# A change to a kernel

A Trainium2 kernel in raw Bass for eight cores. Each change is traced through the code before it is run; then its result is given, and at the end why.

## The inputs

From the reference program:

~~~python
D_MODEL = 1024
BATCH = 1
SEQ = 512
DEPTH = 1
N_META = 16
D_RNN = D_MODEL
N_RNN_BLOCKS = 4
RNN_BLOCK = D_RNN // N_RNN_BLOCKS
CONV_WIDTH = 4
LRU_C = 8.0
POOL_WINDOWS = (2, 4, 8, 16)
N_POOL_GROUPS = len(POOL_WINDOWS)
D_POOL = D_MODEL // 2
POOL_GROUP = D_POOL // N_POOL_GROUPS
N_BRANCH = 2
D_IN_PROJ = 2 * D_RNN + D_POOL + N_BRANCH * D_MODEL
PEER_HEADS = 8
PEER_NKEYS = 128
N_EXPERTS = PEER_NKEYS * PEER_NKEYS
PEER_DK = 256
PEER_HALF = PEER_DK // 2
PEER_TOPK = 16
PEER_TOKENS_PER_STEP = 256
ALPHA = (2.0 * DEPTH) ** 0.25
BETA = (8.0 * DEPTH) ** -0.25
LN_EPS = 1e-5
kernel_name = "hybrid_rglru_pool_peer_deepnorm"
_drawn_inputs = setup_inputs
def setup_inputs(seed: int = 0) -> dict:
    key = jax.random.key(seed)
    ks = jax.random.split(key, 26)
    f32 = jnp.float32
    nrm = lambda k, shape, scale: jax.random.normal(k, shape, f32) * scale
    L = DEPTH
    u_a = jax.random.uniform(ks[11], (L, D_RNN), f32, minval=0.9, maxval=0.999)
    a_base = u_a ** (1.0 / LRU_C)
    return {
        "x": nrm(ks[0], (BATCH, SEQ, D_MODEL), 1.0),
        "meta": nrm(ks[1], (N_META, D_MODEL), 1.0),
        "ln_in_g": 1.0 + nrm(ks[2], (D_MODEL,), 0.02),
        "ln_in_b": nrm(ks[3], (D_MODEL,), 0.02),
        "w_in": nrm(ks[4], (L, D_MODEL, D_IN_PROJ), D_MODEL ** -0.5),
        "conv_w": nrm(ks[5], (L, CONV_WIDTH, D_RNN), CONV_WIDTH ** -0.5),
        "conv_b": nrm(ks[6], (L, D_RNN), 0.01),
        "w_rg": nrm(ks[7], (L, N_RNN_BLOCKS, RNN_BLOCK, RNN_BLOCK), RNN_BLOCK ** -0.5),
        "b_rg": nrm(ks[8], (L, N_RNN_BLOCKS, RNN_BLOCK), 0.01),
        "w_ig": nrm(ks[9], (L, N_RNN_BLOCKS, RNN_BLOCK, RNN_BLOCK), RNN_BLOCK ** -0.5),
        "b_ig": nrm(ks[10], (L, N_RNN_BLOCKS, RNN_BLOCK), 0.01),
        "lru_L": jnp.log(a_base) - jnp.log1p(-a_base),
        "w_proj_a": nrm(ks[12], (L, D_RNN, D_MODEL), D_RNN ** -0.5),
        "pool_w": nrm(ks[13], (L, N_POOL_GROUPS, POOL_GROUP, POOL_GROUP), POOL_GROUP ** -0.5),
        "pool_scale": 1.0 + nrm(ks[14], (L, D_POOL), 0.02),
        "w_proj_b": nrm(ks[15], (L, D_POOL, D_MODEL), D_POOL ** -0.5),
        "w_out": nrm(ks[16], (L, D_MODEL, D_MODEL), BETA * D_MODEL ** -0.5),
        "ln1_g": 1.0 + nrm(ks[17], (L, D_MODEL), 0.02),
        "ln1_b": nrm(ks[18], (L, D_MODEL), 0.02),
        "w_q": nrm(ks[19], (L, D_MODEL, PEER_HEADS * PEER_DK), D_MODEL ** -0.5),
        "sub_keys": nrm(ks[20], (L, PEER_HEADS, 2, PEER_NKEYS, PEER_HALF), PEER_HALF ** -0.5),
        "expert_u": nrm(ks[21], (L, N_EXPERTS, D_MODEL), D_MODEL ** -0.5),
        "expert_v": nrm(ks[22], (L, N_EXPERTS, D_MODEL), BETA),
        "ln2_g": 1.0 + nrm(ks[23], (L, D_MODEL), 0.02),
        "ln2_b": nrm(ks[24], (L, D_MODEL), 0.02),
    }
def setup_inputs(seed=0):
    import zlib
    import numpy as np
    out = dict(_drawn_inputs(seed))
    spreads = {}
    factors = {'b_rg': 46.517, 'b_ig': 35.107, 'pool_scale': 3.332, 'ln2_g': 8.487, 'ln2_b': 8.286}
    for name, (base, spread) in spreads.items():
        noise = np.random.default_rng([zlib.crc32(name.encode()), seed]).standard_normal(out[name].shape)
        drawn = base * np.exp(spread * noise) if base else spread * noise
        out[name] = __import__('jax').numpy.asarray(drawn.astype(out[name].dtype))
    for name, factor in factors.items():
        out[name] = (out[name] * factor).astype(out[name].dtype)
    return out
~~~

## The kernel

This version passes the check below. Parts that the changes do not touch are left out, as marked.

~~~python
from contextlib import ExitStack
import concourse.bass as bass
from concourse import mybir
F32 = mybir.dt.float32
F32R = mybir.dt.float32r
U32 = mybir.dt.uint32
ALU = mybir.AluOpType
ACT = mybir.ActivationFunctionType
AX_X = mybir.AxisListType.X
CORES = 8
P = 128
D = 1024
HD = D // 2
META = 16
N = 512
OWN = N // CORES
SEQ = META + N
C = D // P
# ... lines 19 to 21 left out
PW = OWN + 16
HEADS = 8
KEYS = 128
# ... lines 25 to 31 left out
TILES = ((SEQ - OWN, OWN), (0, P), (P, P), (2 * P, P), (3 * P, SEQ - OWN - 3 * P))
NT = len(TILES)
OWN_TILE = 0
SPREAD_TILE = 1
SPLIT_ORDER = (1, 2, 0, 3, 4)
SPAN = (slice(0, 2 * P), slice(2 * P, SEQ))
X_UNITS = [(0, 0), (1, 0), (0, 1), (1, 1)] + [(c, half) for c in range(2, C) for half in range(2)]
X_AT = {unit: u for u, unit in enumerate(X_UNITS)}
CW, CB, BR, BI, LL, PSC, GIN, BIN, MASK = 0, 32, 40, 48, 56, 64, 68, 76, 84
RESETS = N // OWN - 1
NPAR = MASK + RESETS
RING = 20
BUFS = 8
LATE_BUFS = 2
QUERY_AT = (4, 13)
DUP_AT = 25
ROWS_AT = 22
PIECES = ((0, 1), (2, 3))
BATCH = OWN // 2
GROUPS = P // BATCH
GC = D // GROUPS
BATCH_SLOTS = SLOTS // 2
QUERY_ORDER = (0, 2, 4, 6, 1, 3, 5, 7)
HEAD_COLS = 2 * P
GLA_FILL = (2, 3, 5, C, C, C)
GLB_FILL = (0, 0, 0, 0, 2, C)
RETRIEVE_AT = {6 + TOPK * rd: rd + 1 for rd in range(ROUNDS - 1)}
# ... lines 59 to 61 left out
OUT_ORDER = (0, 1, 4, 5, 2, 3, 6, 7)
def logits(fill):
    return [(kind, k) for kind, ends in (("gla", GLA_FILL), ("glb", GLB_FILL))
            for k in range(ends[fill - 1] if fill else 0, ends[fill])]
STREAM = ([("gr", 0), ("gr", 1), ("rnn", 0), ("gr", 2), ("rnn", 1)] + [("gr", k) for k in range(3, C)]
# ... lines 67 to 69 left out
          + [("yb", k) for k in range(POOL_GROUPS)] + [("ya", k) for k in range(C)]
# ... lines 71 to 75 left out
RNN = [("x", 0), ("x", 1), ("x", 2), ("x", 3), ("g", 0), ("x", 4), ("x", 5), ("g", 1), ("x", 6), ("x", 7),
# ... lines 77 to 79 left out
class Steps:
    def __init__(self, eng, sem):
        self.eng, self.sem, self.n = eng, sem, 0
    def done(self, ins):
        ins.then_inc(self.sem, 1)
        self.n += 1
    def wait(self):
        self.eng.wait_ge(self.sem, self.n)
def layer(nc, xs_d, ln_d, par_d, ident_d, pair_d, sel_d, iota_d, poolw_d, wgr_d, wgl_d, wxp_d, wrnn_d,
# ... lines 89 to 95 left out
    def place(name, shape, dt, cursor=top):
        t = nc.alloc_sbuf_tensor_at(name, shape, dt, offset=cursor[0])
        cursor[0] += size(shape)
        assert cursor[0] <= nc.sbuf_usable_end, (name, cursor[0] - nc.sbuf_usable_end)
        return t
    ring = place("ring", [P, RING, D], F32)
    ident = place("ident", [P, P], F32)
# ... lines 103 to 119 left out
    mgt = gr
# ... lines 121 to 131 left out
    at_x = [r[0]]
# ... lines 133 to 139 left out
    yat = place("yat", [P, C, OWN], F32, in_chunk(0))
    tha = place("tha", [P, HD], F32, in_chunk(1))
    thb = place("thb", [P, HD], F32, in_chunk(2))
# ... lines 143 to 155 left out
        rows = TILES[t][1]
# ... lines 157 to 160 left out
        rows = TILES[t][1]
        return ht32[:, :, PW - OWN:PW] if t == OWN_TILE else h32[:, (t - 1) % 2, :, 0:rows]
    r = [region]
    wo = place("wo", [P, C, D], F32, r)
    assert r[0] <= region + 2 * C * SEQ * 4
    ln_rows = place("ln_rows", [P, 2, 2, GC], F32, r)
    pick = place("pick", [P, GROUPS, BATCH], F32, r)
    keys = place("keys", [P, 2, D], F32, r)
    masks = place("masks", [P, GROUPS, P], F32, r)
    sel4 = place("sel4", [P, BATCH], F32, r)
    gb = place("gb", [P, 2, 2, GC], F32, r)
    xn = place("xn", [P, 2, GC], F32, r)
    h1t = place("h1t", [P, 2, 2, GROUPS, BATCH], F32, r)
# ... lines 174 to 186 left out
    kk = place("kk", [P, 2, 8], F32, r)
    idx = place("idx", [P, SLOTS], U32, r)
    last_idx = place("last_idx", [P, 2, SPLIT_SLOTS], U32, r)
    last_f = place("last_f", [P, SPLIT_SLOTS], F32, r)
    ce = place("ce", [P, ROUNDS, TOPK], F32, r)
    wsum = place("wsum", [P, ROUNDS, 2], F32, r)
    wts = place("wts", [P, SLOTS], F32, r)
    z = place("z", [P, SLOTS], F32, r)
    gz = place("gz", [P, SLOTS], F32, r)
    diag = place("diag", [P, DIAGS, BATCH], F32, r)
    uv = [place(f"uv{s}", [P, 2 * D], F32, r) for s in range(BUFS - LATE_BUFS)]
    r = [region]
    h1 = place("h1", [P, 2, GC], F32, r)
    h1dup = place("h1dup", [P, 2, D], F32, r)
    junk = place("junk", [P, D], F32, r)
    final = place("final", [P, 2, GC], F32, r)
    uv += [place(f"uv{s}", [P, 2 * D], F32, r) for s in range(BUFS - LATE_BUFS, BUFS)]
    assert r[0] <= region + 4 * C * D
    with ExitStack() as ctx:
        ps = ctx.enter_context(nc.psum_tensor("ps", [P, 8, 512], F32))
        def sem(name):
            return ctx.enter_context(nc.semaphore(name))
        ring_in = [sem(f"ring_in{s}") for s in range(RING)]
        x_in = [sem(f"x_in{k}") for k in range(NT)]
        ln_in, ln1_in, keys_in, wo_in, ident_in, par_in, const_in, pool_in = (
            sem(s) for s in ("ln_in", "ln1_in", "keys_in", "wo_in", "ident_in", "par_in", "const_in", "pool_in"))
        o_done, h1dup_done, h1dup_ready = sem("o_done"), sem("h1dup_done"), sem("h1dup_ready")
        cleared, pick_ready, mask_ready = sem("cleared"), sem("pick_ready"), sem("mask_ready")
        cols_done, cols_ready, spread, gb_ready = sem("cols_done"), sem("cols_ready"), sem("spread"), sem("gb_ready")
        alpha_ready = sem("alpha_ready")
        used = sem("used")
        rnn_hi, rnn_split = sem("rnn_hi"), sem("rnn_split")
        dve_step, act_step = sem("dve_step"), sem("act_step")
        one_ready, nmean_ready = sem("one_ready"), sem("nmean_ready")
        var_ready, sd_ready, h_ready = sem("var_ready"), sem("sd_ready"), sem("h_ready")
        tr_done, rows_act, rows_dve, ht_hi_done, ht_split = (
            sem(s) for s in ("tr_done", "rows_act", "rows_dve", "ht_hi_done", "ht_split"))
        gr_ready, gelt_done, gelt_ready, th_ready = (
            sem(s) for s in ("gr_ready", "gelt_done", "gelt_ready", "th_ready"))
        lam_e, lam_ready = sem("lam_e"), sem("lam_ready")
        x_done, x_evac, conv_done, xc_hi_done, xc_split = (
            sem(s) for s in ("x_done", "x_evac", "conv_done", "xc_hi_done", "xc_split"))
        ri_done, ri_evac, gi_done, a_done, th_done, a2_done, mm_done, mult_done, ya_ready = (
            sem(s) for s in ("ri_done", "ri_evac", "gi_done", "a_done", "th_done", "a2_done", "mm_done", "mult_done",
                             "ya_ready"))
        pooled_ready, xp_ready, poolt_done, poolt_ready, mixt_done, mixt_ready = (
            sem(s) for s in ("pooled_ready", "xp_ready", "poolt_done", "poolt_ready", "mixt_done", "mixt_ready"))
        thb_ready, mrg_ready, mgt_done, mgt_act, mgt_dve = (
            sem(s) for s in ("thb_ready", "mrg_ready", "mgt_done", "mgt_act", "mgt_dve"))
        pst_ready, pst_done, nvar_ready, nsd_ready, xn_ready, h1_ready = (
            sem(s) for s in ("pst_ready", "pst_done", "nvar_ready", "nsd_ready", "xn_ready", "h1_ready"))
        h1t_done, h1t_act, h1t_dve, q_done, q_ready, qt_done, qt_ready, s_ready = (
            sem(s) for s in ("h1t_done", "h1t_act", "h1t_dve", "q_done", "q_ready", "qt_done", "qt_ready", "s_ready"))
        idx_ready, ce_ready, cexp_done = sem("idx_ready"), sem("ce_ready"), sem("cexp_done")
        uv_in = [sem(f"uv_in{s}") for s in range(BUFS)]
# ... lines 242 to 253 stand in the diff
        def ring_slot(name):
            return POS[name] % RING
        def ring_full(name):
            return ring_in[ring_slot(name)], 16 * (POS[name] // RING + 1)
        def multiplied(kind):
            return used, max(CONSUMED[name] for name in STREAM if name[0] == kind)
        def rnn_multiplied(m):
            kind, k = RNN[m]
            return (x_done, X_AT[(k, 1)] + 1) if kind == "x" else (ri_done, 8 * k + 8)
        block = ctx.enter_context(nc.Block())
        @block.sync
        def _(sp):
            def source(name):
                kind, k = name
                rows = slice(k * P, (k + 1) * P)
                if kind == "rnn":
                    return wrnn_d[k]
                if kind == "xp":
                    return wxp_d[k]
                if kind[0] == "q":
                    return wq_d[k + C * int(kind[1])]
                if kind in ("gla", "glb"):
                    return wgl_d["gla glb".split().index(kind), rows]
                return {"gr": wgr_d, "ya": wpa_d, "yb": wpb_d}[kind][rows]
            def stream(names):
                for name in names:
                    i = POS[name]
                    if i >= RING:
                        last = STREAM[i - RING]
                        sp.wait_ge(rnn_split if last[0] == "rnn" else used, CONSUMED[last])
                    sp.dma_start(ring[:, i % RING, :], source(name)).then_inc(ring_in[i % RING], 16)
# ... lines 285 to 303 left out
            for b in range(2):
                sp.wait_ge(out_ready, b + 1)
                for g in range(GROUPS if b == 0 else 2):
                    sp.dma_start(out_d[b * BATCH:(b + 1) * BATCH, g * GC:(g + 1) * GC],
                                 final[g * BATCH:(g + 1) * BATCH, b, :]).then_inc(out_stored, 16)
            sp.wait_ge(out_stored, 2 * GROUPS * 16)
        @block.gpsimd
        def _(pool):
            G = nc.gpsimd
            pool.wait_ge(x_done, len(X_UNITS))
            for k in range(C):
                G.dma_start(wo[:, k, :], wo_d[k * P:(k + 1) * P, :]).then_inc(wo_in, 16)
# ... lines 316 to 320 left out
            for g in range(GROUPS):
                G.memset(pick[g * BATCH:g * BATCH + 1, g, :], 1.0).then_inc(pick_ready, 1)
# ... lines 323 to 327 left out
            for j in range(SLOTS):
# ... lines 329 to 332 left out
                if j == BUFS - LATE_BUFS:
                    pool.wait_ge(o_done, 2)
                if j >= BUFS:
                    pool.wait_ge(v_used, j - BUFS + 1)
                if j < SLOTS - SPLIT_SLOTS:
                    G.indirect_dma_start(uv[j % BUFS][:, :], None, uv_d,
                                         bass.IndirectOffsetOnAxis(ap=idx[:, j:j + 1], axis=0))\
                        .then_inc(uv_in[j % BUFS], 16)
            rows = uv_d.rearrange("e (h d) -> (e h) d", h=2)
            for half in range(2):
                for i in range(SPLIT_SLOTS):
                    slot = (SLOTS - SPLIT_SLOTS + i) % BUFS
                    G.indirect_dma_start(uv[slot][:, half * D:(half + 1) * D], None, rows,
                                         bass.IndirectOffsetOnAxis(ap=last_idx[:, half, i:i + 1], axis=0))\
                        .then_inc(last_v_in[i] if half else uv_in[slot], 16)
        @block.tensor
        def _(pe):
            mm = nc.tensor.matmul
            def three(out, lhi, llo, rhi, rlo, start, stop):
                mm(out, lhi, rhi, start=start, stop=False)
                mm(out, lhi, rlo, start=False, stop=False)
                return mm(out, llo, rhi, start=False, stop=stop)
            def halves(bank, stationary, tile, start, stop):
                for half in range(2):
                    last = mm(ps[half * OWN:(half + 1) * OWN, bank, :], stationary,
                              tile[:, half * HD:(half + 1) * HD], start=start, stop=stop)
                return last
            def own_product(kind, ks, bank, stationary, total):
                for k in ks:
# ... lines 362 to 372 stand in the diff
                    pe.wait_ge(rows_act, t - 1)
                    pe.wait_ge(rows_dve, t - 1)
                rows = TILES[t][1]
                per = C // len(TR_BANK[t])
                for b, bank in enumerate(TR_BANK[t]):
                    for k in range(per):
                        c = b * per + k
                        w = 512 // per
                        last = nc.tensor.transpose(ps[:, bank, k * w:k * w + rows],
                                                   tile_rows(t)[:, c * P:(c + 1) * P], ident[0:rows, 0:rows])
                    last.then_inc(tr_done, 1)
            def square_transposes(banks, src, done, at=0, squares=HD // P, per_bank=2, ready=None):
                for b in range(0, squares, per_bank):
                    if ready is not None:
                        pe.wait_ge(ready, b // per_bank + 1)
                    for j in range(b, min(b + per_bank, squares)):
                        out = ps[:, banks[j // per_bank], j % per_bank * P:(j % per_bank + 1) * P]
                        last = nc.tensor.transpose(out, src[:, at + j * P:at + (j + 1) * P], ident[:, :])
                    last.then_inc(done, 1)
            def keep_warm(times, bank):
                for _ in range(times):
                    nc.tensor.transpose(ps[:, bank, 0:P], ident[:, :], ident[:, :])
            def x_unit(c, half):
                u, m = X_AT[(c, half)], RNN_AT[("x", c)]
# ... lines 397 to 399 left out
                cols = SPAN[half]
                out = ps[:, X_BANK[u % 2], 0:cols.stop - cols.start]
                for k in range(C):
# ... lines 403 to 405 left out
                    last = three(out, whi[:, m % 2, w], wlo[:, m % 2, w], ht_hi[:, k, cols], ht_lo[:, k, cols],
                                 k == 0, k == C - 1)
                last.then_inc(x_done, 1)
# ... lines 409 to 411 left out
            def gates_of(n):
# ... lines 413 to 415 left out
                for o in range(4):
                    for half in range(2):
# ... lines 418 to 420 left out
                        cols = SPAN[half]
                        for kc in range(2):
                            at = (o // 2) * 512 + kc * 256 + (o % 2) * P
                            x = (2 * n + kc) % 4
                            last = three(ps[:, RI_BANK[u % len(RI_BANK)], 0:cols.stop - cols.start],
                                         whi[:, m % 2, at:at + P], wlo[:, m % 2, at:at + P],
                                         xc_hi[:, x, cols], xc_lo[:, x, cols], kc == 0, kc == 1)
                        last.then_inc(ri_done, 1)
# ... lines 429 to 457 left out
            nc.tensor.transpose(ps[:, COLS_BANK, 0:2 * C], ln1_rows[0:2 * C, :], ident[0:2 * C, 0:2 * C]).then_inc(cols_done, 1)
            for k in range(C):
                name = ("xp", k // 2)
                if k % 2 == 0:
                    pe.wait_ge(*ring_full(name))
                for g in range(POOL_GROUPS):
# ... lines 464 to 466 left out
                    last = mm(ps[g % 2 * OWN:(g % 2 + 1) * OWN, XP_BANK, g // 2 * P:(g // 2 + 1) * P], pooled[g][:, k, :],
                              ring[:, ring_slot(name), col:col + P], start=k == 0 and g < 2, stop=k == C - 1 and g >= 2)
                if k % 2 == 1:
                    last.then_inc(used, 1)
            logits_of(2)
            pe.wait_ge(xp_ready, 1)
            square_transposes((POOLT_BANK,), xp, poolt_done, 0, POOL_GROUPS // 2)
# ... lines 474 to 478 left out
            for g in range(POOL_GROUPS):
                last = mm(ps[:, MIXT_BANK, g * OWN:(g + 1) * OWN], poolw[:, g, :], poolt[:, g, :],
                          start=True, stop=True)
            last.then_inc(mixt_done, 1)
# ... lines 483 to 488 left out
            gates_of(3)
            logits_of(5)
            pe.wait_ge(mixt_ready, POOL_GROUPS)
            own_product("yb", range(POOL_GROUPS), YB_BANK, lambda g: mixt[:, g, :], POOL_GROUPS)
            pe.wait_ge(alpha_ready, 1)
            pe.wait_ge(ri_evac, 4 * C)
            for b in range(2):
# ... lines 496 to 533 stand in the diff
                for g in range(GROUPS):
                    last = mm(ps[:, PST_BANK[n], 6 * g:6 * g + 6], masks[:, g, :], stats[:, n, 0:6], start=True, stop=True)
                last.then_inc(pst_done, 1)
            def normal_transposes(b):
                for j in range(2):
                    pe.wait_ge(xn_ready, 2 * b + j + 1)
                    nc.tensor.transpose(ps[:, H1T_BANK[b][j], 0:P], xn[:, b, j * P:(j + 1) * P], ident[:, :])\
                        .then_inc(h1t_done, 1)
            def query_product(b, n, ks=QUERY_ORDER):
                for k in ks:
                    if n == 0:
                        pe.wait_ge(*((h1t_dve, b + 1) if k % 2 else (h1t_act, GROUPS * b + k // 2 + 1)))
                    if b == 0:
                        pe.wait_ge(*ring_full((f"q{n}", k)))
                    last = grouped(Q_BANK[2 * b + n], h1t[:, b, k % 2, k // 2, :], ring[:, ring_slot((f"q{n}", k)), :],
                                   k == QUERY_ORDER[0], k == QUERY_ORDER[-1])
                if k == QUERY_ORDER[-1]:
                    last.then_inc(q_done, 1)
            def query_transposes(rd):
                pe.wait_ge(q_ready, rd + 1)
                square_transposes((QT_BANK[rd],), q[:, rd % 2, :], qt_done, 0, 2)
            def scores(rd):
                pe.wait_ge(qt_ready, rd + 1)
                pe.wait_ge(keys_in, 16)
                for p in range(2):
                    for g in range(GROUPS):
                        key, query = (2 * g + p) * KEYS, p * P + g * BATCH
                        last = mm(ps[g * BATCH:(g + 1) * BATCH, S_BANK[rd], p * KEYS:(p + 1) * KEYS],
                                  qt[:, rd % 2, query:query + BATCH], keys[:, rd % 2, key:key + KEYS], start=True, stop=True)
                last.then_inc(s_ready, 1)
            def norm_rows(n):
                for i in range(2):
                    for g in range(GROUPS):
                        last = mm(ps[g * BATCH:(g + 1) * BATCH, LN_BANK, i * GC:(i + 1) * GC], pick[:, g, :],
                                  ln_rows[:, n, i, :], start=True, stop=True)
                last.then_inc(spread, 1)
            def duplicated(b):
                for half in range(2):
                    for g in (2 * half, 2 * half + 1):
                        last = mm(ps[:, DUP_BANK[b][half], g % 2 * GC:(g % 2 + 1) * GC], masks[:, g, :], h1[:, b, :],
                                  start=True, stop=True)
                    last.then_inc(h1dup_done, 1)
            def residual(b):
                mm(ps[:, F_BANK[b], 0:GC], alpha_ident[:, :], h1[:, b, :], start=True, stop=False)
            def slot(j):
                pe.wait_ge(diag_ready, j + 1)
                if j >= SLOTS - SPLIT_SLOTS:
# ... lines 581 to 604 stand in the diff
            pe.wait_ge(ce_ready, 1)
            collected(1)
            for j in range(SLOTS):
                slot(j)
                if j == 1:
                    pe.wait_ge(h1dup_ready, 2)
                    normal_transposes(1)
# ... lines 612 to 614 left out
                for n, first in enumerate(QUERY_AT):
                    if 0 <= j - first < C:
                        query_product(1, n, QUERY_ORDER[j - first:j - first + 1])
                    if j == first + C + 1:
                        query_transposes(2 + n)
                    if j == first + C + 3:
                        pe.wait_ge(ce_ready, 1)
                        scores(2 + n)
# ... lines 623 to 636 left out
        def _(act):
            S_ = nc.scalar
            ch = Steps(act, act_step)
            S_.dma_start(ident[:, :], ident_d).then_inc(ident_in, 16)
            S_.dma_start(par[:, :], par_d).then_inc(par_in, 16)
            def deviation(t):
                rows = TILES[t][1]
                act.wait_ge(var_ready, max(t, 1))
                S_.activation(sdev[0:rows, t:t + 1], mv[0:rows, t, 1:2], ACT.Sqrt, bias=eps[0:rows, 0:1]).then_inc(sd_ready, 1)
            def row_spread(t):
# ... lines 647 to 652 left out
                S_.activation(sdev[:, t:t + 1], ssq[:, 0:1], ACT.Sqrt, bias=eps[:, 0:1], scale=1.0 / D).then_inc(sd_ready, 1)
# ... lines 654 to 662 left out
            def weight_high(m):
                act.wait_ge(*ring_full(("rnn", m)))
                if m >= 2:
                    act.wait_ge(*rnn_multiplied(m - 2))
                S_.activation(whi[:, m % 2, :], ring[:, ring_slot(("rnn", m)), :], ACT.Copy).then_inc(rnn_hi, 1)
# ... lines 668 to 674 left out
            def x_out(c, half):
                u, cols = X_AT[(c, half)], SPAN[half]
# ... lines 677 to 679 left out
                S_.activation(xrp[:, c % 2, CONV - 1 + cols.start:CONV - 1 + cols.stop],
                              ps[:, X_BANK[u % 2], 0:cols.stop - cols.start], ACT.Copy).then_inc(x_evac, 1)
# ... lines 682 to 706 left out
            act.wait_ge(*multiplied("gr"))
            S_.activation(gr[:, :], ps[:, GR_BANK, :], ACT.Gelu_apprx_tanh).then_inc(gr_ready, 1)
            ch.done(S_.activation(lam[:, 0, :], par[:, LL:LL + C], ACT.Abs))
            ch.wait()
            S_.activation(lam[:, 1, :], lam[:, 0, :], ACT.Exp, scale=-1.0).then_inc(lam_e, 1)
            def xc_high(c):
# ... lines 713 to 715 left out
                S_.activation(xc_hi[:, c % 4, :], X[:, c, :], ACT.Copy).then_inc(xc_hi_done, 1)
            def gates_out(n, outputs=range(4)):
# ... lines 718 to 720 left out
                for o in outputs:
                    for half in range(2):
# ... lines 723 to 725 left out
                        cols = SPAN[half]
                        S_.activation((RT, IT)[o // 2][:, (2 * n + o % 2) % 4, cols],
                                      ps[:, RI_BANK[u % len(RI_BANK)], 0:cols.stop - cols.start], ACT.Tanh,
                                      bias=halfb[:, b:b + 1], scale=0.5).then_inc(ri_evac, 1)
            def decayed(c):
                act.wait_ge(ri_evac, 8 * (c // 2) + 2 * (c % 2) + 2)
                if c >= 4:
                    act.wait_ge(ya_ready, c - 3)
                four = lam[:, 9, c:c + 1]
                S_.activation(A[:, c % 4, :], RT[:, c % 4, :], ACT.Exp, bias=four, scale=four).then_inc(a_done, 1)
            def decay_tanh(c):
                minus = lam[:, 10, c:c + 1]
                S_.activation(M[:, c % 4, :], RT[:, c % 4, :], ACT.Tanh, bias=minus, scale=minus).then_inc(th_done, 1)
            def squared_decay(c):
# ... lines 740 to 742 left out
                S_.activation(rt, rt, ACT.Exp, bias=eight, scale=eight).then_inc(a2_done, 1)
# ... lines 744 to 748 left out
            def multiplier(c):
                act.wait_ge(mm_done, c + 1)
                S_.activation(M[:, c % 4, :], M[:, c % 4, :], ACT.Sqrt).then_inc(mult_done, 1)
            def mixed_out():
                act.wait_ge(mixt_done, 1)
                for g in range(POOL_GROUPS):
                    S_.activation(mixt[:, g, :], ps[:, MIXT_BANK, g * OWN:(g + 1) * OWN], ACT.Copy,
                                  scale=par[:, PSC + g:PSC + g + 1]).then_inc(mixt_ready, 1)
# ... lines 757 to 783 left out
            act.wait_ge(*multiplied("xp"))
            S_.activation(xp[:, 0:QUARTERS], ps[:, XP_BANK, 0:QUARTERS], ACT.Copy).then_inc(xp_ready, 1)
            decay(1)
            act.wait_ge(poolt_done, 1)
            S_.activation(poolt[:, :, :].rearrange("p g t -> p (g t)"), ps[:, POOLT_BANK, 0:POOL_GROUPS * OWN],
                          ACT.Copy).then_inc(poolt_ready, 1)
# ... lines 790 to 807 left out
            ch.done(S_.activation(lam[:, 11, 1:2], lam[:, 11, 0:1], ACT.Tanh))
# ... lines 809 to 820 left out
            decay_tanh(6)
            gates_out(3, (3,))
            decay(7)
            for c in range(4, C):
                multiplier(c)
            act.wait_ge(*multiplied("gla"))
            act.wait_ge(ya_ready, 3)
            S_.activation(tha[:, :], ps[:, GLA_BANK, :], ACT.Tanh, scale=0.5).then_inc(th_ready, 1)
# ... lines 829 to 835 stand in the diff
            def even_chunks(b):
                act.wait_ge(h1t_done, 2 * b + 1)
                for g in range(GROUPS):
                    S_.activation(h1t[:, b, 0, g, :], ps[:, H1T_BANK[b][0], g * BATCH:(g + 1) * BATCH], ACT.Identity,
                                  bias=ln1_cols[:, 1, 0, g:g + 1], scale=ln1_cols[:, 0, 0, g:g + 1]).then_inc(h1t_act, 1)
            def query_kept(rd):
                act.wait_ge(q_done, rd + 1)
                S_.activation(q[:, rd % 2, :], ps[:, Q_BANK[rd], 0:HEAD_COLS], ACT.Copy).then_inc(q_ready, 1)
            def transposes_kept(rd):
                act.wait_ge(qt_done, rd + 1)
                S_.activation(qt[:, rd % 2, :], ps[:, QT_BANK[rd], 0:HEAD_COLS], ACT.Copy).then_inc(qt_ready, 1)
            def rows_kept(n):
                act.wait_ge(spread, n + 1)
                S_.activation(gb[:, n, :, :].rearrange("p i d -> p (i d)"), ps[:, LN_BANK, :], ACT.Copy).then_inc(gb_ready, 1)
            def duplicates(b):
                for half in range(2):
                    act.wait_ge(h1dup_done, 2 * b + half + 1)
                    S_.activation(h1dup[:, b, half * HD:(half + 1) * HD], ps[:, DUP_BANK[b][half], :], ACT.Copy)\
                        .then_inc(h1dup_ready, 1)
            def weights_exp(rd):
                act.wait_ge(ce_ready, rd + 1)
                S_.activation(ce[:, rd, :], ce[:, rd, :], ACT.Exp).then_inc(cexp_done, 1)
            deviation_of(0)
# ... lines 859 to 868 stand in the diff
                if j in RETRIEVE_AT:
                    weights_exp(RETRIEVE_AT[j])
                act.wait_ge(z_ready, j + 1)
                S_.activation(gz[:, j:j + 1], z[:, j:j + 1], ACT.Gelu_apprx_tanh).then_inc(gz_ready, 1)
                for n, first in enumerate(QUERY_AT):
                    if j == first + C:
                        query_kept(2 + n)
# ... lines 876 to 879 left out
                if j == ROWS_AT + 1:
                    rows_kept(1)
# ... lines 882 to 886 left out
            act.wait_ge(out_ready, 2)
            for g in range(2, GROUPS):
                S_.dma_start(out_d[BATCH:, g * GC:(g + 1) * GC], final[g * BATCH:(g + 1) * BATCH, 1, :]).then_inc(out_stored, 16)
        @block.vector
        def _(dve):
# ... lines 892 to 958 left out
            V.tensor_scalar(alpha_ident[:, :], ident[:, :], ALPHA, None, ALU.mult).then_inc(alpha_ready, 1)
# ... lines 960 to 1033 left out
            def recurrence(c):
                dve.wait_ge(mult_done, c + 1)
                dve.wait_ge(gi_done, c + 1)
                ch.done(V.tensor_tensor(X[:, c, :], X[:, c, :], M[:, c % 4, :], ALU.mult))
                ch.wait()
                ch.done(V.tensor_tensor_scan(M[:, c % 4, :], A[:, c % 4, :], X[:, c, :], 0.0, ALU.mult, ALU.add))
                ch.wait()
                dve.wait_ge(gelt_ready, 2)
                at = (c % 4) * P + (c // 4) * OWN
                V.scalar_tensor_tensor(yat[:, c, :], M[:, c % 4, SEQ - OWN:SEQ], 0.5, gelt[:, at:at + OWN], ALU.mult,
                                       ALU.mult)\
                    .then_inc(ya_ready, 1)
# ... lines 1046 to 1054 left out
            for n in range(2):
                if n:
                    recurrence(0)
                conv(2 * n + 2)
                if n:
                    weight_low(3 * n + 4)
                    recurrence(1)
# ... lines 1062 to 1072 left out
            recurrence(2)
# ... lines 1074 to 1076 left out
            xc_low(6)
            xc_low(7)
            recurrence(3)
            for c in (4, 5):
                gated_input(c)
            for c in (4, 5):
                squared_multiplier(c)
# ... lines 1084 to 1101 stand in the diff
            ch.wait()
            for g in range(GROUPS):
                own = slice(g * BATCH, (g + 1) * BATCH)
                V.tensor_copy(masks[own, g, :].rearrange("p (c t) -> p c t", t=BATCH),
                              sel4[own, :].unsqueeze(1).to_broadcast([BATCH, GROUPS, BATCH])).then_inc(mask_ready, 1)
            def group_stats(n, values):
                V.bn_stats(stats[:, n, 0:6], values).then_inc(pst_ready, 1)
            def whole_stats(n):
                dve.wait_ge(pst_done, n + 1)
                V.bn_aggr(nstat[:, n, 0:2], ps[:, PST_BANK[n], 0:6 * GROUPS]).then_inc(nvar_ready, 1)
# ... lines 1112 to 1115 left out
            def output_stats(b):
                dve.wait_ge(o_done, b + 1)
                group_stats(b, ps[:, O_BANK[b], 0:GC])
            def normalised(b):
                inverse_deviation(b)
                for j in range(2):
                    V.tensor_scalar(xn[:, b, j * P:(j + 1) * P], ps[:, O_BANK[b], j * P:(j + 1) * P], nstat[:, b, 0:1],
                                    nstat[:, b, 3:4], ALU.subtract, ALU.mult).then_inc(xn_ready, 1)
            def odd_chunks(b):
                dve.wait_ge(cols_ready, 2)
                dve.wait_ge(h1t_done, 2 * b + 2)
                square = ps[:, H1T_BANK[b][1], 0:P].rearrange("p (g t) -> p g t", t=BATCH)
                weight, bias = (ln1_cols[:, i, 1, :].unsqueeze(2).to_broadcast([P, GROUPS, BATCH]) for i in range(2))
                ch.done(V.tensor_tensor(h1t[:, b, 1, :, :], square, weight, ALU.mult))
                ch.wait()
                V.tensor_tensor(h1t[:, b, 1, :, :], h1t[:, b, 1, :, :], bias, ALU.add).then_inc(h1t_dve, 1)
            def weighted(b):
                dve.wait_ge(gb_ready, 1)
                dve.wait_ge(o_done, 2)
# ... lines 1135 to 1137 left out
                V.tensor_tensor(h1[:, b, :], h1[:, b, :], gb[:, 0, 1, :], ALU.add).then_inc(h1_ready, 1)
# ... lines 1139 to 1142 left out
            def decode(rd, at, bits):
# ... lines 1144 to 1172 left out
                V.scalar_tensor_tensor(idx[:, rd * TOPK + at + skip:rd * TOPK + at + 8], kk[:, 0, skip:], float(KEYS),
                                       kk[:, 1, skip:], ALU.mult, ALU.add).then_inc(idx_ready, 1)
            def sums_of_pairs(out, n):
                return V.tensor_tensor(out.rearrange("p (a b) -> p a b", b=n),
                                       sv[:, 0, 0:n].unsqueeze(2).to_broadcast([P, n, n]),
                                       sv[:, 1, 0:n].unsqueeze(1).to_broadcast([P, n, n]), ALU.add)
            def retrieve(rd):
                lists = [ps[:, S_BANK[rd], p * KEYS:(p + 1) * KEYS] for p in range(2)]
                dve.wait_ge(s_ready, rd + 1)
# ... lines 1182 to 1188 left out
                if rd == 0:
                    V.scalar_tensor_tensor(idx[:, 0:1], si[:, 0, 0:1], float(KEYS), si[:, 1, 0:1], ALU.mult, ALU.add)\
                        .then_inc(idx_ready, 1)
                ch.done(V.tensor_copy(sif[:, :, 0:8], si[:, :, 0:8]))
                ch.wait()
                ch.done(sums_of_pairs(few, 8))
                ch.wait()
                ch.done(V.max(cv[:, 0:8], few))
                ch.wait()
# ... lines 1198 to 1203 stand in the diff
                ch.wait()
                for p in range(2):
                    ch.done(V.max(sv[:, p, 8:16], S2[:, p, :]))
                ch.wait()
                for p in range(2):
                    ch.done(V.max_index(si[:, p, 8:16], sv[:, p, 8:16], S2[:, p, :]))
                ch.done(sums_of_pairs(comb[:, :], TOPK))
# ... lines 1211 to 1218 left out
                V.tensor_scalar(ce[:, rd, :], cv[:, :], cv[:, 0:1], None, ALU.subtract).then_inc(ce_ready, 1)
                ch.wait()
                decode(rd, 8, 4)
            def weigh(rd):
                dve.wait_ge(cexp_done, rd + 1)
                ch.done(V.tensor_reduce(wsum[:, rd, 0:1], ce[:, rd, :], AX_X, ALU.add))
                ch.wait()
                ch.done(V.reciprocal(wsum[:, rd, 1:2], wsum[:, rd, 0:1]))
                ch.wait()
                ch.done(V.tensor_scalar(wts[:, rd * TOPK:(rd + 1) * TOPK], ce[:, rd, :], wsum[:, rd, 1:2], None,
                                        ALU.mult))
                ch.wait()
            def hidden(j):
                dve.wait_ge(uv_in[j % BUFS], 16 * (j // BUFS + 1))
# ... lines 1233 to 1250 left out
            def finished(b):
                inverse_deviation(2 + b)
                V.scalar_tensor_tensor(final[:, b, :], final[:, b, :], nstat[:, 2 + b, 3:4], gb[:, 1, 1, :],
                                       ALU.mult, ALU.add).then_inc(out_ready, 1)
# ... lines 1255 to 1285 left out
def kernel(x, meta, ln_in_g, ln_in_b, w_in, conv_w, conv_b, w_rg, b_rg, w_ig, b_ig, lru_L,
# ... lines 1287 to 1294 left out
    def stationary(w):
# ... lines 1296 to 1334 left out
    for core in range(CORES):
        rows = META + OWN * (core + 1)
# ... lines 1337 to 1343 left out
        return nc.dram_tensor(name, a.shape, mybir.dt.from_np(a.dtype), kind="ExternalInput").ap()
# ... lines 1345 to 1350 left out
~~~

## The check

Each version is built for the chip and then run in the instruction-level simulator with its race detector on. The run must end, and the outputs must be finite and agree with the reference within bounds. A version can fail by a data race, a semaphore race, a deadlock, NaN or inf, wrong values, a read of memory that it has not written, or a refusal by the build. The simulator fills memory that was never written with NaN and refuses most reads of bytes that still belong to an earlier tile.

## Change 1, to the kernel above

~~~diff
--- before.py
+++ after.py
@@ -242,12 +242,12 @@
         last_v_in = [sem(f"last_v_in{i}") for i in range(SPLIT_SLOTS)]
         z_ready, gz_ready, diag_ready, v_used = (
             sem(s) for s in ("z_ready", "gz_ready", "diag_ready", "v_used"))
-        out_ready, out_stored = sem("out_ready"), sem("out_stored")
+        branch_done, out_ready, out_stored = sem("branch_done"), sem("out_ready"), sem("out_stored")
         X_BANK, RI_BANK = (0, 1), (2, 3, 4)
         TR_BANK = ((6, 7), (2, 3), (4, 5), (2, 3), (4, 5))
         GR_BANK, GELT_BANK, GLA_BANK, GLB_BANK = 7, (7, 5), 6, 7
-        XP_BANK, POOLT_BANK, MIXT_BANK, YB_BANK, YA_BANK, O_BANK = 5, 5, 5, 5, 4, (3, 2)
-        MGT_BANK, PST_BANK, H1T_BANK = (0, 1), (4, 6, 4, 4), ((0, 1), (0, 1))
+        XP_BANK, POOLT_BANK, MIXT_BANK, YB_BANK, YA_BANK, O_BANK = 5, 5, 5, 5, (4, 7), (3, 2)
+        MGT_BANK, PST_BANK, H1T_BANK = (0, 1), (4, 6, 4, 4), ((0, 6), (0, 1))
         Q_BANK, QT_BANK, S_BANK, F_BANK = (5, 5, 3, 3), (3, 3, 2, 2), (6, 4, 6, 0), (5, 3)
         COLS_BANK, LN_BANK, DUP_BANK, WARM_BANK = 7, 7, ((0, 1), (1, 7)), 2
         QUARTERS = HD // 2
@@ -362,11 +362,25 @@
                     pe.wait_ge(*ring_full((kind, k)))
                     halves(bank, stationary(k), ring[:, ring_slot((kind, k)), :], k == 0, k == total - 1)\
                         .then_inc(used, 1)
+            def grouped(bank, stationary, moving, start, stop, at=0):
+                for g in range(GROUPS):
+                    last = mm(ps[g * BATCH:(g + 1) * BATCH, bank, at:at + GC], stationary, moving[:, g * GC:(g + 1) * GC],
+                              start=start, stop=stop)
+                return last
+            def gate_product(k):
+                pe.wait_ge(*ring_full(("gla", k)))
+                for b in range(2):
+                    last = grouped(GLA_BANK, own_rows(k)[:, b * BATCH:(b + 1) * BATCH], ring[:, ring_slot(("gla", k)), :],
+                                   k == 0 and b == 0, k == C - 1 and b == 1, b * GC)
+                last.then_inc(used, 1)
             def own_rows(k):
                 return ht32[:, k, PW - OWN:PW]
             def logits_of(fill):
                 for kind, k in logits(fill):
-                    own_product(kind, range(k, k + 1), GLA_BANK if kind == "gla" else GLB_BANK, own_rows, C)
+                    if kind == "gla":
+                        gate_product(k)
+                    else:
+                        own_product(kind, range(k, k + 1), GLB_BANK, own_rows, C)
             def row_transposes(t):
                 pe.wait_ge(h_ready, t + 1)
                 if t >= 3:
@@ -496,38 +510,41 @@
                 for k in QUERY_ORDER:
                     mm(ps[k // 2 * BATCH:(k // 2 + 1) * BATCH, O_BANK[b], k % 2 * P:(k % 2 + 1) * P],
                        own_rows(k)[:, b * BATCH:(b + 1) * BATCH], alpha_ident[:, :], start=k % 2 == 0, stop=False)
-            def merged_out(j):
-                return ps[:, MGT_BANK[j // 2], j % 2 * P:(j % 2 + 1) * P]
-            for c in range(C):
-                pe.wait_ge(ya_ready, c + 1)
-                own_product("ya", range(c, c + 1), YA_BANK, lambda k: yat[:, k, :], C)
+            def branch_product(b, ks):
+                for c in ks:
+                    if b == 0:
+                        pe.wait_ge(*ring_full(("ya", c)))
+                        pe.wait_ge(ya_ready, c + 1)
+                    last = grouped(YA_BANK[b], yat[:, c, b * BATCH:(b + 1) * BATCH], ring[:, ring_slot(("ya", c)), :],
+                                   c == 0, c == C - 1)
+                    if b == 1:
+                        last.then_inc(used, 1)
+                return last
+            def merge_pool(b):
+                out = ps[:, MGT_BANK[b], 0:C * BATCH].rearrange("p (h j t) -> p h j t", h=2, t=BATCH)
+                tokens = ident[:, :].rearrange("p (h t) -> p h t", h=2)[:, :, b * BATCH:(b + 1) * BATCH]
+                for j in range(HD // P):
+                    mm(out[:, :, j, :], thb[:, j * P:(j + 1) * P], tokens, start=j == 0, stop=False)
+            def merge_branch(b):
+                pe.wait_ge(mrg_ready, b + 1)
+                out = ps[:, MGT_BANK[b], 0:C * BATCH].rearrange("p (g j t) -> p g j t", j=2, t=BATCH)
+                for j in range(2):
+                    last = mm(out[:, :, j, :], tha[:, b * GC + j * P:b * GC + (j + 1) * P],
+                              ident[:, :].rearrange("p (g t) -> p g t", t=BATCH), start=False, stop=j == 1)
+                last.then_inc(mgt_done, 1)
+            branch_product(0, range(C - 1))
             pe.wait_ge(thb_ready, 1)
-            for j in range(HD // P):
-                mm(merged_out(j), thb[:, j * P:(j + 1) * P], ident[:, :], start=j % 2 == 0, stop=False)
             for b in range(2):
-                pe.wait_ge(mrg_ready, b + 1)
-                for j in (2 * b, 2 * b + 1):
-                    last = mm(merged_out(j), tha[:, j * P:(j + 1) * P], ident[:, :], start=False, stop=j % 2 == 1)
-                last.then_inc(mgt_done, 1)
-            def chunk_of(t):
-                def rows(k):
-                    at = (k % 4) * P + (k // 4) * OWN
-                    return t[:, at:at + OWN]
-                return rows
-            pe.wait_ge(mgt_act, 1)
+                merge_pool(b)
+            branch_product(0, range(C - 1, C)).then_inc(branch_done, 1)
+            merge_branch(0)
             pe.wait_ge(wo_in, 16 * C)
-            merged_rows = chunk_of(mgt)
-            def grouped(bank, stationary, moving, start, stop):
-                for g in range(GROUPS):
-                    last = mm(ps[g * BATCH:(g + 1) * BATCH, bank, 0:GC], stationary, moving[:, g * GC:(g + 1) * GC],
-                              start=start, stop=stop)
-                return last
             def output_product(b, ks):
                 for k in ks:
-                    if b == 0 and k == 2:
-                        pe.wait_ge(mgt_dve, 1)
-                    last = grouped(O_BANK[b], merged_rows(k)[:, b * BATCH:(b + 1) * BATCH], wo[:, k, :], False,
-                                   k == OUT_ORDER[-1])
+                    if k in (0, C // 2):
+                        pe.wait_ge((mgt_act, mgt_dve)[k // (C // 2) if b == 0 else 0], b + 1)
+                    last = grouped(O_BANK[b], mgt[:, b * GC + k * BATCH:b * GC + (k + 1) * BATCH], wo[:, k, :], False,
+                                   k == C - 1)
                 return last
             def collected(n):
                 pe.wait_ge(pst_ready, n + 1)
@@ -581,24 +598,27 @@
                     pe.wait_ge(last_v_in[j - SLOTS + SPLIT_SLOTS], 16)
                 grouped(F_BANK[j // BATCH_SLOTS], diag[:, j % DIAGS, :], uv[j % BUFS][:, D:], False,
                         j % BATCH_SLOTS == BATCH_SLOTS - 1).then_inc(v_used, 1)
-            output_product(0, OUT_ORDER).then_inc(o_done, 1)
-            output_product(1, OUT_ORDER[0:1])
+            output_product(0, range(C)).then_inc(o_done, 1)
+            branch_product(1, range(1))
             pe.wait_ge(mask_ready, GROUPS)
             collected(0)
-            output_product(1, OUT_ORDER[1:4])
+            branch_product(1, range(1, 4))
             normal_transposes(0)
             query_product(0, 0)
-            output_product(1, OUT_ORDER[4:5])
+            branch_product(1, range(4, 5))
             query_transposes(0)
-            output_product(1, OUT_ORDER[5:6])
+            branch_product(1, range(5, 6))
             scores(0)
-            output_product(1, OUT_ORDER[6:8]).then_inc(o_done, 1)
+            branch_product(1, range(6, C))
+            query_product(0, 1)
+            merge_branch(1)
+            query_transposes(1)
+            output_product(1, range(2))
+            scores(1)
+            output_product(1, range(2, C)).then_inc(o_done, 1)
             pe.wait_ge(ln_in, 16 * GROUPS)
             pe.wait_ge(pick_ready, GROUPS)
             norm_rows(0)
-            query_product(0, 1)
-            query_transposes(1)
-            scores(1)
             pe.wait_ge(h1_ready, 1)
             duplicated(0)
             residual(0)
@@ -829,7 +849,7 @@
             act.wait_ge(*multiplied("glb"))
             S_.activation(thb[:, :], ps[:, GLB_BANK, :], ACT.Tanh, scale=0.5).then_inc(th_ready, 1)
             act.wait_ge(mgt_done, 1)
-            S_.activation(mgt[:, 0:QUARTERS], ps[:, MGT_BANK[0], 0:QUARTERS], ACT.Copy, scale=0.5).then_inc(mgt_act, 1)
+            S_.activation(mgt[:, 0:P], ps[:, MGT_BANK[0], 0:P], ACT.Copy, scale=0.5).then_inc(mgt_act, 1)
             def deviation_of(n):
                 act.wait_ge(nvar_ready, n + 1)
                 S_.activation(nstat[:, n, 2:3], nstat[:, n, 1:2], ACT.Sqrt, bias=eps[:, 0:1]).then_inc(nsd_ready, 1)
@@ -859,10 +879,12 @@
             even_chunks(0)
             query_kept(0)
             transposes_kept(0)
-            rows_kept(0)
             query_kept(1)
+            act.wait_ge(mgt_done, 2)
+            S_.activation(mgt[:, GC:2 * GC], ps[:, MGT_BANK[1], 0:GC], ACT.Copy, scale=0.5).then_inc(mgt_act, 1)
             transposes_kept(1)
             weights_exp(0)
+            rows_kept(0)
             duplicates(0)
             deviation_of(1)
             for j in range(SLOTS):
@@ -1084,18 +1106,20 @@
             for c in (6, 7):
                 gated_input(c)
                 squared_multiplier(c)
-            for c in range(4, C):
+            for c in range(4, C - 1):
                 recurrence(c)
             dve.wait_ge(th_ready, 2)
             dve.wait_ge(*multiplied("yb"))
             V.scalar_tensor_tensor(thb[:, :], thb[:, :], 1.0, ps[:, YB_BANK, :], ALU.add, ALU.mult).then_inc(thb_ready, 1)
-            dve.wait_ge(*multiplied("ya"))
-            for half in range(2):
-                cols = slice(half * QUARTERS, (half + 1) * QUARTERS)
-                V.scalar_tensor_tensor(tha[:, cols], tha[:, cols], 1.0, ps[:, YA_BANK, cols], ALU.add, ALU.mult)\
+            recurrence(C - 1)
+            def gated_branch(b):
+                dve.wait_ge(*(multiplied("ya") if b else (branch_done, 1)))
+                cols = slice(b * GC, (b + 1) * GC)
+                V.scalar_tensor_tensor(tha[:, cols], tha[:, cols], 1.0, ps[:, YA_BANK[b], 0:GC], ALU.add, ALU.mult)\
                     .then_inc(mrg_ready, 1)
-            dve.wait_ge(mgt_done, 2)
-            V.tensor_scalar(mgt[:, QUARTERS:], ps[:, MGT_BANK[1], 0:QUARTERS], 0.5, None, ALU.mult).then_inc(mgt_dve, 1)
+            gated_branch(0)
+            dve.wait_ge(mgt_done, 1)
+            V.tensor_scalar(mgt[:, P:GC], ps[:, MGT_BANK[0], P:GC], 0.5, None, ALU.mult).then_inc(mgt_dve, 1)
             dve.wait_ge(const_in, 32)
             dve.wait_ge(cleared, 3)
             ch.done(V.tensor_tensor(sel4[:, :], sel2[:, 0:BATCH], sel2[:, BATCH:OWN], ALU.add))
@@ -1198,6 +1222,8 @@
                 ch.done(V.max_index(ci[:, 0:8], cv[:, 0:8], few))
                 ch.wait()
                 decode(rd, 0, 3)
+                if rd == 0:
+                    gated_branch(1)
                 for p in range(2):
                     ch.done(V.match_replace(out=S2[:, p, :], in_to_replace=sv[:, p, 0:8], in_values=lists[p],
                                             imm_value=NEG))
~~~

### Trace

1. Hunks in order.
- Banks and names: new semaphore `branch_done`; `YA_BANK` 4 becomes (4, 7); `H1T_BANK[0]` (0, 1) becomes (0, 6).
- PE helpers: `grouped` moves up and gains `at`; `gate_product` fills bank 6 as four 32-row groups by two 256-column batches.
- PE merge: `branch_product`, `merge_pool` and `merge_branch` replace the joint products; `mgt` columns become `b*256 + k*32`.
- PE order: the second ya batch threads between the query steps; `merge_branch(1)` and `output_product(1)` come later, and so does `norm_rows(0)`.
- ACT: the first mgt copy shrinks to columns 0:128 of bank 0; a second copies 256 columns of bank 1; `rows_kept(0)` moves after `weights_exp(0)`.
- DVE: `recurrence(7)` follows thb; `gated_branch(0)`; mgt columns 128:256 are copied from bank 0; `gated_branch(1)` sits inside `retrieve(0)`.

2. Gate accumulation. At k=0, b=0 the four matmuls have start=True at partitions 0, 32, 64 and 96, columns 0:256. Then b=1 writes columns 256:512 with start=False. Are those bits stale? The Trainium skill (PSUM page) says `first_mm` clears the whole bank for each written quadrant, so b=1 at k=0 overwrites. At k=3 both batches add; k=7, b=1 stops. After ACT's tanh, `tha[32g+t, 256b+c]` is token 32b+t, column 256g+c. `gated_branch(b)` uses `cols = slice(b*GC, (b+1)*GC)` with `YA_BANK[b]` columns 0:256, where row 32g+t has the same meaning. The layouts agree.

3. Merge indices. `merge_pool(0)` views 256 columns as (h=2, j=4, t=32). For j=0, h=1 the destination is column 128+t, and the moving identity picks row 64+t of `thb`, so this is chunk 4. j=3, h=1 lands at 224+t, chunk 7. start=True at j=0 clears the bank and j=1..3 overwrite their own columns. `merge_branch(0)` views (g=4, j=2, t=32): g=3, j=1 lands at 7*32+t, from `tha[96+t, 128:256]`, column 896+m, chunk 7. It adds onto set bits. Shapes [2,32] and [4,32] match on both sides. `output_product` reads `mgt[:, b*256+k*32 : +32]`, the same chunk order. Arithmetic is sound.

4. Ring. `used` for ya now rises only in batch 1: c=0 before `collected(0)`, c=1..3 before `query_product(0, 0)`. Can a query tile wait on a ya tile not yet released? The stream tail after ya is left out. If the sixteen q tiles close it, the last reaches back 20 places to ya 3. The q0 tiles reach back before ya altogether, and ya 0..3 are released before any q tile is needed. On that reading there is no cycle. Batch 0 always reads a ya tile before batch 1 on the in-order PE.

5. Bank reuse. Bank 4: `ri_evac >= 32` precedes the first ya product; `collected(0)` waits `pst_ready`, which DVE increments after `gated_branch(0)`. Bank 7: GLB was read before `thb_ready`, on which PE waited; `branch_product(1, range(1))` starts later. `norm_rows(0)` into 7 comes after `merge_branch(1)`, which waited `mrg_ready` 2, after DVE's read. Bank 6: `tha` had been evacuated, as DVE's `th_ready` 2 precedes `thb_ready`; `scores(0)` writes it after `h1t_dve` 1. Bank 1 holds the pool half until `merge_branch(1)`; the new `H1T_BANK[0]` keeps transposes out of it. Bank 0 is rewritten by `normal_transposes(0)` only after PE waited `mgt_act` 1 and `mgt_dve` 1. Banks 5 and 3 are guarded by `q_ready` 1 and `qt_ready` 1.

6. Cycle around batch 1. PE issues batch-1 c=6,7, then `query_product(0, 1)`, then `merge_branch(1)` on `mrg_ready` 2. DVE reaches `gated_branch(1)` after `s_ready` 1 and waits `used` for all ya, already issued. ACT runs `query_kept(1)` on `q_done` 2, the mgt copy on `mgt_done` 2, then `transposes_kept(1)`. PE's `output_product(1, range(2))` needs `mgt_act` 2 and `scores(1)` needs `qt_ready` 2; both follow. `rows_kept(0)` needs `spread` 1, issued after `output_product(1)`, while `weights_exp(0)` needs only `ce_ready` 1 from `retrieve(0)`. A cycle would arise if DVE ran `weighted(0)` (wait `o_done` 2) before `retrieve(0)`; the DVE main sequence is left out.

7. Lifetimes. `yat` and upper `tha` now live into `retrieve(0)`. Could a gather into `uv0`, released by the first `idx_ready`, or the `masks` write land on them? `yat` and `tha` sit at `in_chunk(0)` and `in_chunk(1)`, whose definition is left out, as are the waits of lines 285-303. The overlap cannot be formed. `wo` is protected: `weighted` and the late uv gathers wait `o_done` 2.

8. The first mgt evacuation. ACT: `act.wait_ge(mgt_done, 1)` then `S_.activation(mgt[:, 0:P], ps[:, MGT_BANK[0], 0:P], ...)`. DVE: `dve.wait_ge(mgt_done, 1)` then `V.tensor_scalar(mgt[:, P:GC], ps[:, MGT_BANK[0], P:GC], ...)`. Are these two bank-0 reads ordered? ACT increments `mgt_act`, which DVE does not await; DVE increments `mgt_dve`, which ACT does not await. Both cover all 128 partitions, hence all four quadrants. Before the change ACT read `MGT_BANK[0]` and DVE `MGT_BANK[1]`. The PSUM page of the Trainium skill states that any two different engines on one bank and quadrant collide, ScalarE-read with VectorE-read and disjoint columns included, and asks for guarding by bank. The same `mgt_done` increment releases both reads. ACT's preceding work is thb's tanh, finished before `thb_ready`, so ACT is already parked; DVE has just finished `gated_branch(0)`, which itself enabled the merge. Both are idle and start nearly together.

9. The other split evacuations avoid this: `even_chunks(0)` reads bank 0 while `odd_chunks(0)` now reads bank 6. The second mgt copy is ACT alone on bank 1. `gated_branch(1)` reads batch 1's product in bank 7, with no other reader of that product in the printed lines. Its only PSUM tensor input is that bank, so the operand is legal. Its write to `tha` columns 256:512 is clear of PE's earlier read of 0:256.

10. Weighing. Layout, accumulation bits and the printed semaphore counts hold. The one fault supported by printed lines is the unordered ACT and DVE access to bank 0 after `mgt_done` 1, met on practically every schedule. The unseen overlay of `yat` and `tha` would also appear as a race. The remaining doubt is whether the detector counts a read against a read in one bank. The forecast is a PSUM bank conflict.

Verdict before the run: it fails with a data race (chance of passing: 40 in 100).

### Result

The version failed with a data race.

~~~text
PsumBankConflict: PSUM bank conflict (core 0): Activation READ(ps) and the earlier DVE READ(ps) both use PSUM bank 0, partitions 0-31, and nothing orders them: the earlier instruction is DVE instruction #196 and engine Activation is only synchronized with DVE instructions through #195.
Prior Instruction I-3209 : DVE TensorScalarPtr wait:S[mgt_done]>=1 out=[dt.float32@gr_65_set+128:[[512, 128], [1, 128]]] in=[dt.float32@ps_set+128:[[4096, 128], [1, 128]], 0.5] op0=AluOpType.mult reverse0=False op1=AluOpType.bypass reverse1=False apply_transpose=False is_tensor_scalar_addr=False is_scalar_tensor_tensor=False is_tensor_tensor_scan=False negate_second_output=False  update:S[mgt_dve]++1
Current Instruction I-2625 : ACT Activation wait:S[mgt_done]>=1 out=[dt.float32@gr_65_set:[[512, 128], [1, 128]]] in=[dt.float32@ps_set:[[4096, 128], [1, 128]], 0, 0.5, 0] func=ActivationFunctionType.Copy  update:S[mgt_act]++1
~~~

## Trying a fix

Step 8 of the trace found this fault. The message's Prior Instruction I-3209 is the DVE copy into `mgt[:, P:GC]`, DVE #196; I-2625 is the ACT copy of `mgt[:, 0:P]`, synchronized only through #195. Making DVE wait for `mgt_act` 1 orders the bank 0 reads and keeps the split.

~~~diff
--- before.py
+++ after.py
@@ -1119,5 +1119,5 @@
                     .then_inc(mrg_ready, 1)
             gated_branch(0)
-            dve.wait_ge(mgt_done, 1)
+            dve.wait_ge(mgt_act, 1)
             V.tensor_scalar(mgt[:, P:GC], ps[:, MGT_BANK[0], P:GC], 0.5, None, ALU.mult).then_inc(mgt_dve, 1)
             dve.wait_ge(const_in, 32)
~~~

ACT increments `mgt_act` when its bank 0 read completes, and that read already waits for `mgt_done` 1, so DVE is ordered after both. ACT needs nothing from DVE between these points, and the second `mgt_act` increment follows `gated_branch(1)`, so neither a cycle nor a semaphore race appears. The remaining doubt is the left-out placement and waits around `yat`, `tha`, `keys` and `pick`, which could hide a race or a deadlock. Chance of passing: 66 in 100.

The patched version failed with a data race.

~~~text
RaceCondition: Single-core race (core 0)
WRITE(uv0_125) without proper synchronization with prior op READ(yat_77) which is PE instruction #945, but this WRITE is only synchronized with PE instructions through #941. The current op is SDMA packets on SWDGE queue 0 (qPoolDynamic) engines 0,1,2,3,4,5,6,7,8,9,10,11,12,13,14,15 (#13 on engine 0).
Prior Instruction I-1683 :  PE Matmult out=[dt.float32@ps_set+396800:[[4096, 32], [1, 256]]] in=[dt.float32@ring_49_set+11008:[[20480, 128], [1, 256]], dt.float32@yat_77_set+416:[[512, 128], [1, 32]]] start_tensor_calc=False stop_tensor_calc=False tile_size=(128, 32) tile_position=(0, 96)  update:S[used]++1
[cut]
~~~

### A second try, on top of the first

The bank 0 conflict is gone, and a second fault that it hid now shows. SWDGE writes `uv0` while PE #945 reads `yat`. Offset 416 is 6*64+32, so this is batch 1 of c=6, in `branch_product(1, range(6, C))`, which follows `scores(0)`, likely ending at #941. `s_ready` 1 lets `retrieve(0)` increment `idx_ready`, and likely only that frees the first gather. The change moved those `yat` reads behind `scores(0)`, along with `gated_branch(1)` and `merge_branch(1)` on `tha`, placed one `in_chunk` further on and so likely under a gather too. This repair holds the gathers until both tiles are dead. `mgt_done` 2 follows PE's last reads of both; waiting for `used` alone would leave `tha` open. Later gathers follow on the Pool. The message's end is cut.

~~~diff
--- before.py
+++ after.py
@@ -331,4 +331,6 @@
                 if j == 1 or j and j % 8 == 0:
                     pool.wait_ge(idx_ready, j // 8 + 2)
+                if j == 0:
+                    pool.wait_ge(mgt_done, 2)
                 if j == BUFS - LATE_BUFS:
                     pool.wait_ge(o_done, 2)
~~~

PE issues `merge_branch(1)` after all of `branch_product(1)`, and it waits for DVE's last write to `tha`, so `mgt_done` 2 covers both tiles, and `thb` too. Two is its final count. No printed PE or DVE step before it needs a gather, and the `wo` loads and `pick` memsets come earlier on the Pool, so no cycle is visible. Overlays by DVE or ACT temporaries, and left-out waits tied to `o_done` or `spread`, remain the risk. Chance of passing: 76 in 100.

The patched version passed the check.

The pass confirms both repairs together, in the simulator only; the patched version was not run on a chip. The second wait cures the `yat` race, but gives up the overlap of the gathers before slot `BUFS - LATE_BUFS` with batch 1's last products and `merge_branch(1)`. Choosing `mgt_done` over `used` rests on a guess that a gather also covers `tha`, which no run tested. The lines that place `yat` and those that hold the first gather until then are left out, so that part rests on the message. Placing the first gather buffers clear of `yat` would be another place to mend.

## Why change 1 failed

The rule behind the first fault is on the Trainium skill's PSUM page: two different engines must not access one bank and quadrant at once, reads and disjoint columns included. Separate banks protected the two evacuations before the change. That page measured ScalarE-read with VectorE-read raising `PSUM_COLLISION`, with mostly wrong reader data. On a chip the fault would be met whenever the two reads overlap, and their shared release makes that likely (not run).

The rule behind the second is about lifetime: where two tiles share bytes, each write of the later one to those bytes must be ordered after the earlier one's last use of them, read or write, not only after some earlier use. Before the change PE had finished with `yat` and `tha` before the first scores, so as far as these two tiles go any gather that followed those scores was safe without a wait of its own.

The trace in hindsight. The forecast was right, and by the real cause. Step 8 decided it. The result settles the doubt in step 10: the detector does count a read against a read in one bank. Steps 4, 6 and 7 rested partly on left-out lines (the stream tail, the DVE main sequence, `in_chunk`). Step 7 asked whether a gather into `uv0`, released by the first `idx_ready`, could land on `yat`. The first try's run answered yes: that was a second fault, hidden until the bank conflict was cured. The same question about `tha` stays open. The patched version passed, so the cycles considered in steps 4 and 6 do not occur in it.

To carry over. When a change regroups a PSUM result into fewer banks, recheck every evacuation split between ScalarE and VectorE: accesses of two engines need different banks or quadrants, or something that orders them, even where both are reads at disjoint columns. When a change moves a tile's last use later, recheck every buffer that reuses the tile's bytes, and what releases the writes to them.
